# A change to a kernel

A Trainium2 kernel in Tile. Each change is traced through the code before it is run; then its result is given, and at the end why.

## The inputs

From the reference program:

~~~python
D_MODEL = 1024
BATCH = 1
SEQ = 512
DEPTH = 2
GLA_HEADS = 4
GLA_DK = D_MODEL // 2 // GLA_HEADS
GLA_DV = D_MODEL // GLA_HEADS
GLA_GATE_RANK = 16
GLA_TAU = 16.0
GLA_CHUNK = 64
NSA_HEADS = 16
NSA_GROUPS = 4
NSA_HPG = NSA_HEADS // NSA_GROUPS
NSA_HEAD_DIM = D_MODEL // NSA_HEADS
CMP_BLOCK = 32
CMP_STRIDE = 16
CMP_HIDDEN = 256
SLC_BLOCK = 64
SLC_TOP_N = 16
WINDOW = 512
Q_BLOCK = 128
ROPE_THETA = 500000.0
ROT_DIM = NSA_HEAD_DIM // 4
N_EXPERTS = 16
N_EXPERT_GROUPS = 4
EXPERTS_PER_GROUP = N_EXPERTS // N_EXPERT_GROUPS
TOP_K = 2
D_FF_EXPERT = D_MODEL // 4
DN_ALPHA = (2 * DEPTH) ** 0.25
DN_BETA = (8 * DEPTH) ** -0.25
LN_EPS = 1e-5
NEG = -1e30
BIG = 1e30
N_GLA_LAYERS = (DEPTH + 1) // 2
N_NSA_LAYERS = DEPTH // 2
GLA_IN = 2 * GLA_HEADS * GLA_DK + 2 * GLA_HEADS * GLA_DV + GLA_GATE_RANK
NSA_IN = NSA_HEADS * NSA_HEAD_DIM + 6 * NSA_GROUPS * NSA_HEAD_DIM + 3 * NSA_HEADS
kernel_name = 'hybrid_gla_nsa_moe_deepnorm'
_drawn_inputs = setup_inputs
def setup_inputs(seed: int = 0) -> dict:
    key = jax.random.key(seed)
    ks = jax.random.split(key, 20)
    f32 = jnp.float32
    def nrm(k, shape, scale):
        return jax.random.normal(k, shape, f32) * scale
    D = D_MODEL
    nG, nN = N_GLA_LAYERS, N_NSA_LAYERS
    cmp_in = CMP_BLOCK * NSA_HEAD_DIM
    return {
        'x': nrm(ks[0], (BATCH, SEQ, D), 1.0),
        'gla_w_in': nrm(ks[1], (nG, D, GLA_IN), D ** -0.5),
        'gla_w_gate_up': nrm(ks[2], (nG, GLA_GATE_RANK, GLA_HEADS * GLA_DK), GLA_GATE_RANK ** -0.5),
        'gla_b_gate': nrm(ks[3], (nG, GLA_HEADS * GLA_DK), 0.1),
        'gla_norm_g': 1.0 + nrm(ks[4], (nG, GLA_DV), 0.02),
        'gla_w_out': nrm(ks[5], (nG, GLA_HEADS * GLA_DV, D), DN_BETA * (GLA_HEADS * GLA_DV) ** -0.5),
        'nsa_w_in': nrm(ks[6], (nN, D, NSA_IN), D ** -0.5),
        'nsa_w_cmp_k1': nrm(ks[7], (nN, cmp_in, CMP_HIDDEN), cmp_in ** -0.5),
        'nsa_w_cmp_k2': nrm(ks[8], (nN, CMP_HIDDEN, NSA_HEAD_DIM), CMP_HIDDEN ** -0.5),
        'nsa_w_cmp_v1': nrm(ks[9], (nN, cmp_in, CMP_HIDDEN), cmp_in ** -0.5),
        'nsa_w_cmp_v2': nrm(ks[10], (nN, CMP_HIDDEN, NSA_HEAD_DIM), CMP_HIDDEN ** -0.5),
        'nsa_cmp_pe': nrm(ks[11], (nN, CMP_BLOCK, NSA_HEAD_DIM), 0.1),
        'nsa_w_out': nrm(ks[12], (nN, NSA_HEADS * NSA_HEAD_DIM, D), DN_BETA * (NSA_HEADS * NSA_HEAD_DIM) ** -0.5),
        'moe_w_router': nrm(ks[13], (D, N_EXPERTS), D ** -0.5),
        'moe_b_router': nrm(ks[14], (N_EXPERTS,), 0.01),
        'moe_w_gate': nrm(ks[15], (DEPTH, N_EXPERTS, D, D_FF_EXPERT), D ** -0.5),
        'moe_w_up': nrm(ks[16], (DEPTH, N_EXPERTS, D, D_FF_EXPERT), D ** -0.5),
        'moe_w_down': nrm(ks[17], (DEPTH, N_EXPERTS, D_FF_EXPERT, D), DN_BETA * D_FF_EXPERT ** -0.5),
        'ln_g': 1.0 + nrm(ks[18], (DEPTH, 2, D), 0.02),
        'ln_b': nrm(ks[19], (DEPTH, 2, D), 0.02),
    }
def setup_inputs(seed=0):
    import zlib
    import numpy as np
    out = dict(_drawn_inputs(seed))
    spreads = {}
    factors = {'gla_norm_g': 4.232, 'nsa_cmp_pe': 5.331}
    for name, (base, spread) in spreads.items():
        noise = np.random.default_rng([zlib.crc32(name.encode()), seed]).standard_normal(out[name].shape)
        drawn = base * np.exp(spread * noise) if base else spread * noise
        out[name] = __import__('jax').numpy.asarray(drawn.astype(out[name].dtype))
    for name, factor in factors.items():
        out[name] = (out[name] * factor).astype(out[name].dtype)
    return out
~~~

## The kernel

This version passes the check below. Parts that the changes do not touch are left out, as marked.

~~~python
import math
from contextlib import ExitStack, contextmanager
import concourse.bass as bass
import concourse.tile as tile
from concourse import mybir
from concourse._compat import with_exitstack
from concourse.masks import make_identity
F32 = mybir.dt.float32
F16 = mybir.dt.float16
BF16 = mybir.dt.bfloat16
I32 = mybir.dt.int32
U8 = mybir.dt.uint8
AF = mybir.ActivationFunctionType
OP = mybir.AluOpType
AX = mybir.AxisListType
P = 128
D = 1024
KT = 8
NT = 4
S = 512
WS = 64.0
IWS = 1.0 / WS
ALPHA = 4 ** 0.25
EPS = 1e-5
NE = 16
CAP = 96
# ... lines 27 to 33 stand in the diff
NHL = 4
HS = 16.0
NEG = -1e30
class Trunk:
    def __init__(self, ctx, tc, a, out):
        self.ctx, self.tc, self.nc, self.a, self.out = ctx, tc, tc.nc, a, out
        pool = lambda name, bufs, **kw: ctx.enter_context(tc.tile_pool(name=name, bufs=bufs, **kw))
        self.cst = pool("cst", 1)
        self.wp = pool("wp", 1)
        self.xp = pool("xp", 1)
        self.ps = pool("ps", 8, space=bass.MemoryType.PSUM)
# ... lines 45 to 51 stand in the diff
        old = self.ph, self.big, self.na2
        with self.tc.tile_pool(name=name, bufs=1, reuse_waits="tile") as p:
            self.ph = p
            if na2:
                self.big, self.na2 = p, na2
            yield
        self.ph, self.big, self.na2 = old
# ... lines 59 to 69 stand in the diff
    def bank(self, dt=F32):
        return self.ps.tile([P, 512] if dt == F32 else [P, 1024], dt, name="bank", tag="bank")
    def xtile(self, name):
        return self.xp.tile([P, D], F32, name=name, tag="x", bufs=5)
    def A2(self, name="A2"):
        return self.big.tile([P, D], F32, name=name, tag="A2", bufs=self.na2)
    def xt_tile(self, name="xt"):
        return self.xp.tile([P, 2, KT, P], F16, name=name, tag="T", bufs=5)
    def tmp(self, shape, dt, tag, bufs=2):
        return self.ph.tile(shape, dt, name=tag, tag=tag, bufs=bufs)
# ... lines 80 to 93 left out
    def bcast(self, name, row, n, pool=None, tag=None):
        t = (pool or self.cst).tile([P, n], F32, name=tag or name, tag=tag or name)
        self.nc.sync.dma_start(t, bass.AP(tensor=row.tensor, offset=row.offset, ap=[[0, P], [1, n]]))
        return t
    def ln_params(self, i):
        r = []
        for n in ("lng", "lnb"):
            row = self.a[n][i:i + 1]
            t = self.ph.tile([P, D], F32, name=n, tag="ln", bufs=2)
# ... lines 103 to 122 stand in the diff
        hl = self.const([P, 2, n], F16, name)
        nc.scalar.activation(hl[:, 0], src, AF.Copy, scale=scale)
        nc.vector.scalar_tensor_tensor(hl[:, 1], src, scale, hl[:, 0], op0=OP.mult, op1=OP.subtract)
        return hl
    def hilo(self, hi, lo, src):
        self.nc.scalar.activation(hi, src, AF.Copy)
        self.nc.vector.tensor_sub(lo, src, hi)
# ... lines 130 to 138 left out
        ps = self.bank()
# ... lines 140 to 145 left out
    def proj_moving(self, out, w, xt):
        nc = self.nc
        for k in range(KT):
            s = slice(k * 256, (k + 1) * 256)
            nc.tensor.matmul(out, xt[0][:, k], w[0][:, s], start=(k == 0), stop=False)
            nc.tensor.matmul(out, xt[0][:, k], w[1][:, s], start=False, stop=False)
            nc.tensor.matmul(out, xt[1][:, k], w[0][:, s], start=False, stop=(k == KT - 1))
    def load_x(self):
        nc, a = self.nc, self.a
        xT = [self.ph.tile([P, KT, S], F16, name=f"xT{i}", tag="xT", bufs=2) for i in range(2)]
        for k in range(0, KT, 2):
            st = self.wp.tile([P, 2048], F32, name="wst", tag="wst", bufs=NST)
# ... lines 158 to 166 left out
    def transpose_split(self, src, name):
        nc = self.nc
        xt = self.xt_tile(name)
        for half in range(2):
            ps = self.bank()
            for j in range(4):
                k = half * 4 + j
                nc.tensor.transpose(ps[:, j * P:(j + 1) * P], src[:, k * P:(k + 1) * P], self.identf)
            v = ps.rearrange("p (k t) -> p k t", k=4)
            self.hilo(xt[:, 0, half * 4:half * 4 + 4], xt[:, 1, half * 4:half * 4 + 4], v)
        return [xt[:, 0], xt[:, 1]]
    def rsqrt(self, v, n, name):
        nc = self.nc
        t = self.tmp([P, 3, n], F32, "rsq" + name, 2)
        y, u = t[:, 0], t[:, 1]
        nc.vector.tensor_scalar(u.bitcast(I32), v.bitcast(I32), 1, None, op0=OP.logical_shift_right)
        nc.vector.tensor_scalar(y.bitcast(I32), u.bitcast(I32), -1.0, float(0x5F3759DF), op0=OP.mult, op1=OP.add)
        for _ in range(3):
            nc.vector.scalar_tensor_tensor(u, y, -0.5, y, op0=OP.mult, op1=OP.mult)
# ... lines 186 to 224 stand in the diff
        xt = self.xT[t] = self.transpose_split(self.x[t], f"xt{t}")
        o = self.bank()[:, :NE]
        for k in range(KT):
            s = slice(k * NE, (k + 1) * NE)
# ... lines 229 to 235 stand in the diff
        W = a["gla_in"]
        wl = self.split_small(sm["gl"], KT * 16, "wl")
        wgu = self.const([16, 512], F32, "wgu")
        nc.sync.dma_start(wgu, a["gla_gu"])
        ps = self.bank()
        for k in range(KT):
            s = slice(k * 16, (k + 1) * 16)
            nc.tensor.matmul(ps[:16], wl[:, 0, s], xT[0][:, k, :], start=(k == 0), stop=False)
            nc.tensor.matmul(ps[:16], wl[:, 0, s], xT[1][:, k, :], start=False, stop=False)
            nc.tensor.matmul(ps[:16], wl[:, 1, s], xT[0][:, k, :], start=False, stop=(k == KT - 1))
# ... lines 246 to 287 left out
        q2, k2T, dec, PT = [None] * 4, [None] * 4, [], [None] * 4
# ... lines 289 to 363 left out
    def gla_out(self, q2, k2T, dec, PT, v, gr):
        nc = self.nc
        st = [None] * 4
        def heads(p):
# ... lines 368 to 371 left out
            for h in range(4):
                hs = slice(h * 256, (h + 1) * 256)
# ... lines 374 to 395 left out
            for h in range(4):
                hs = slice(h * 256, (h + 1) * 256)
# ... lines 398 to 411 left out
    def moe_consts(self):
        nc = self.nc
        ws = self.small["wr"]
# ... lines 415 to 430 left out
        self.before = self.const([P, P], F16, "before")
        nc.vector.tensor_scalar(self.before, jp, 0.0, None, op0=OP.is_gt)
        self.yslots = self.dr.tile([SLOTS, D], F32, name="yslots")
# ... lines 434 to 436 left out
    def route(self):
        nc = self.nc
        T = lambda shape, name, dt=F32: self.tmp(shape, dt, "rt_" + name, 1)
        V = nc.vector
        s = self.rs
        V.tensor_scalar(s, s, 0.5, 0.5, op0=OP.mult, op1=OP.add)
# ... lines 443 to 453 left out
        V.tensor_tensor(t2, t2, t3, op=OP.max)
# ... lines 455 to 469 left out
        V.tensor_scalar(pen, ing1, 1.0, 1e30, op0=OP.subtract, op1=OP.mult)
# ... lines 471 to 474 left out
        oh = T([P, 2, NT, NE], "oh")
        first_max(mb, self.erank, NE, oh[:, 0], "a")
        V.scalar_tensor_tensor(mb, oh[:, 0], -2e30, mb, op0=OP.mult, op1=OP.add)
        first_max(mb, self.erank, NE, oh[:, 1], "b")
        o16 = T([P, NT, NE], "o16", F16)
        V.tensor_add(o16, oh[:, 0], oh[:, 1])
        pp = self.bank()
        for t in range(NT):
            for u in range(t + 1):
                nc.tensor.matmul(pp[:, t * NE:(t + 1) * NE], self.before if u == t else self.ones, o16[:, u],
                                 start=(u == 0), stop=(u == t))
        pc = pp[:, NT * NE:(NT + 1) * NE]
        for u in range(NT):
            nc.tensor.matmul(pc, self.ones, o16[:, u], start=(u == 0), stop=(u == NT - 1))
# ... lines 489 to 495 stand in the diff
        o2 = oh.rearrange("p c t e -> p c (t e)")
        V.tensor_mul(pr, o2, ov.rearrange("p t e -> p (t e)")[:, None, :].to_broadcast([P, 2, NT * NE]))
        sl = self.tmp([P, 2 * NT], F32, "rt_sl", 1)
        V.tensor_reduce(sl, pr.rearrange("p c (t e) -> p (c t) e", e=NE), axis=AX.X, op=OP.add)
        gi = self.tmp([P, 2 * NT], I32, "rt_gi", 2)
        V.tensor_scalar(gi, sl, float(SLOTS - 1), None, op0=OP.min)
        cm = self.tmp([P, 1], F32, "rt_cm", 1)
        V.tensor_reduce(cm, pc, axis=AX.X, op=OP.max)
        ci = self.tmp([P, 1], I32, "rt_ci", 2)
        V.tensor_copy(ci, cm)
        V.tensor_mul(pr, o2, s.rearrange("p t e -> p (t e)")[:, None, :].to_broadcast([P, 2, NT * NE]))
        gw = self.tmp([P, 2, NT], F32, "rt_gw", 2)
        V.tensor_reduce(gw.rearrange("p c t -> p (c t)"), pr.rearrange("p c (t e) -> p (c t) e", e=NE),
                        axis=AX.X, op=OP.add)
        sm = T([P, NT], "sm")
        V.tensor_add(sm, gw[:, 0], gw[:, 1])
        V.reciprocal(sm, sm)
        V.tensor_mul(gw, gw, sm[:, None, :].to_broadcast([P, 2, NT]))
        V.tensor_scalar(gw, gw, 1.0 / ALPHA, None, op0=OP.mult)
        gm = self.tmp([P, NT, NE], F32, "rt_gm", 2)
        V.tensor_mul(gm, oh[:, 0], gw[:, 0][:, :, None].to_broadcast([P, NT, NE]))
# ... lines 517 to 535 stand in the diff
            oh = self.tmp([P, NT, CAP], F16, "ohe", 3)
            for t in range(NT):
                nc.gpsimd.tensor_scalar(oh[:, t], self.icap, px[:, t, e:e + 1], None, op0=OP.is_equal)
            xh = self.tmp([P, 2, KT, CAP], F16, "xh", 2)
            for half in range(2):
                ps = self.bank()
                for j in range(4):
                    k = half * 4 + j
                    o = ps[:, j * CAP:(j + 1) * CAP]
                    for t in range(NT):
                        for i in range(2):
                            nc.tensor.matmul(o, xs[t][:, i, k * P:(k + 1) * P], oh[:, t], start=(t == 0 and i == 0),
# ... lines 548 to 560 stand in the diff
                    o = hp[:, (2 * i + fb) * CAP:(2 * i + fb + 1) * CAP]
                    for k in range(KT):
                        s = slice(k * 256 + fb * P, k * 256 + fb * P + P)
                        nc.tensor.matmul(o, w[0][:, s], xh[:, 0, k], start=(k == 0), stop=False)
                        nc.tensor.matmul(o, w[1][:, s], xh[:, 0, k], start=False, stop=False)
                        nc.tensor.matmul(o, w[0][:, s], xh[:, 1, k], start=False, stop=(k == KT - 1))
            sg = self.tmp([P, 2 * CAP], F32, "sg", 2)
            nc.scalar.activation(sg, hp[:, :2 * CAP], AF.Silu, scale=IWS)
            h = self.tmp([P, 2 * CAP], F32, "h", 2)
            nc.vector.scalar_tensor_tensor(h, hp[:, 2 * CAP:4 * CAP], HS * IWS, sg, op0=OP.mult, op1=OP.mult)
            hh = self.tmp([P, 2, 2, CAP], F16, "hh", 2)
            h3 = h.rearrange("p (f c) -> p f c", f=2)
# ... lines 573 to 578 stand in the diff
                for fb in range(2):
                    s = slice(fb * D + n * 512, fb * D + n * 512 + 512)
# ... lines 581 to 620 stand in the diff
                    ps = []
                    for w in (wg, wu):
                        b = self.bank()
                        for t in range(NT):
                            o = b[:, t * P:(t + 1) * P]
                            for k in range(KT):
                                s = slice(k * 256 + fb * P, k * 256 + fb * P + P)
                                nc.tensor.matmul(o, w[0][:, s], xT[t][0][:, k], start=(k == 0), stop=False)
                                nc.tensor.matmul(o, w[1][:, s], xT[t][0][:, k], start=False, stop=False)
                                nc.tensor.matmul(o, w[0][:, s], xT[t][1][:, k], start=False, stop=(k == KT - 1))
                        ps.append(b)
                    sg = self.A2("dsg")
                    nc.scalar.activation(sg[:, :S], ps[0], AF.Silu, scale=IWS)
                    nc.vector.scalar_tensor_tensor(sg[:, S:], ps[1], HS * IWS, sg[:, :S], op0=OP.mult, op1=OP.mult)
                    self.hilo(hh[:, 0, fb], hh[:, 1, fb], sg[:, S:])
                for t in range(NT):
                    ts = slice(t * P, (t + 1) * P)
                    for n in range(2):
                        py = self.bank()
                        for fb in range(2):
                            s = slice(fb * D + n * 512, fb * D + n * 512 + 512)
# ... lines 642 to 648 stand in the diff
        T = lambda shape, name, dt=BF16: self.tmp(shape, dt, name, 1)
        self.identb = T([P, P], "identb")
        nc.vector.tensor_copy(self.identb, self.identf)
# ... lines 652 to 677 left out
        nc.vector.tensor_add(x2, x2, w)
    def k_layout(self, kt, kf):
        nc = self.nc
# ... lines 681 to 700 stand in the diff
        rc = sm["rc"].rearrange("p (t d) -> p t d", t=NT)
        rs = sm["rs"].rearrange("p (t d) -> p t d", t=NT)
        ngw = self.split_small(sm["ng"], KT * 48, "ngs")
        kcA, kcB, vc = PT([P, P], "kcA"), PT([P, P], "kcB"), PT([P, 129], "vc")
        kA = [PT([P, 4, S], f"kA{b}") for b in range(2)]
        kB = [PT([P, 4, S], f"kB{b}") for b in range(2)]
        V = [[PT([P, 4, 129], f"V{b}{t}") for t in range(NT)] for b in range(2)]
        qA = [PT([P, NT, 4, P], f"qA{g}") for g in range(4)]
# ... lines 709 to 715 stand in the diff
            for t in range(NT):
                o = gb[:, t * 48:(t + 1) * 48]
                for k in range(KT):
                    s = slice(k * 48, (k + 1) * 48)
                    nc.tensor.matmul(o, xt[t][0][:, k], ngw[:, 0, s], start=(k == 0), stop=False)
                    nc.tensor.matmul(o, xt[t][0][:, k], ngw[:, 1, s], start=False, stop=False)
                    nc.tensor.matmul(o, xt[t][1][:, k], ngw[:, 0, s], start=False, stop=(k == KT - 1))
            g1 = gate.rearrange("p t h b -> p (t h b)")
            nc.scalar.activation(g1, gb[:, :NT * 48], AF.Tanh, scale=0.5 * IWS)
# ... lines 725 to 730 stand in the diff
                nc.scalar.activation(cf[:, :, 1], src, AF.Copy, scale=IWS)
                def post(j):
                    pt = self.bank()
                    for g in range(4):
                        nc.tensor.transpose(pt[:, g * P:(g + 1) * P], cf[:, j * 4 + g].rearrange("p a d -> p (a d)"),
                                            self.identf)
                    t = tp * 2 + j
                    for par in range(2):
                        r = slice(par * 64, par * 64 + 64)
                        sv = pt[r].rearrange("p (g c o e) -> p g c o e", g=4, o=8, e=2)[:, :, :, :, par]
                        dv = lambda i: pl[kind][r, i, :, 0:128].rearrange(
                            "p o (g c) -> p g c o", g=4)[:, :, t * 8:t * 8 + 8]
                        for g in range(4):
                            nc.scalar.copy(dv(0)[:, g], sv[:, g])
                            nc.vector.tensor_sub(dv(1)[:, g], sv[:, g], dv(0)[:, g])
# ... lines 746 to 748 left out
        def compress(kind, b, w):
            p = pl[kind]
            if b == 0:
                pe = sm["pe"].rearrange("p (s o) -> p o s", s=2)
                nc.scalar.copy(p[:, 0, :, 128:130], pe)
                nc.vector.tensor_sub(p[:, 1, :, 128:130], pe, p[:, 0, :, 128:130])
                hm[kind] = T([P, 2, 2, P], "hm" + kind), self.split_small(sm["w2" + kind], 128, "w2" + kind)
            h, w2 = hm[kind]
            o = self.bank()[:, :129]
            for j in range(16):
                ws = slice(j * P, (j + 1) * P)
                rhs = [p[:, i, j % 8, j // 8:j // 8 + 129] for i in range(2)]
                nc.tensor.matmul(o, w[0][:, ws], rhs[0], start=(j == 0), stop=False)
                nc.tensor.matmul(o, w[0][:, ws], rhs[1], start=False, stop=False)
                nc.tensor.matmul(o, w[1][:, ws], rhs[0], start=False, stop=(j == 15))
            bias = T([P, 1], "cb", F32, 2)
            nc.vector.tensor_scalar(bias, o[:, 128:129], IWS, None, op0=OP.mult)
            hx = T([P, 2, P], "hx", F32, 2)
            nc.vector.tensor_scalar(hx[:, 0], o[:, 0:128], IWS, bias, op0=OP.mult, op1=OP.add)
            nc.scalar.activation(hx[:, 1], hx[:, 0], AF.Tanh, scale=0.5)
            nc.vector.scalar_tensor_tensor(hx[:, 0], hx[:, 1], 1.0, hx[:, 0], op0=OP.add, op1=OP.mult)
            self.hilo(h[:, b, 0], h[:, b, 1], hx[:, 0])
            if b == 1:
                self.later(lambda: compress2(kind))
        def compress2(kind):
            h, w2 = hm[kind]
            po = self.bank()[:, :64]
            for b in range(2):
                ws = slice(b * 64, (b + 1) * 64)
# ... lines 778 to 792 left out
            def post():
                pt = self.bank(F16)
                nc.tensor.transpose(pt[:, 0:128], kt[:, 0:128], self.ident)
# ... lines 796 to 801 stand in the diff
            def evac(tp, ps):
                kf = T([P, 2, 4, 64], "kf", F32, 2)
                nc.scalar.activation(flat(kf), flat(ps), AF.Copy, scale=IWS)
                self.rope(kf, bc(rc, tp), bc(rs, tp), [P, 2, 4, 8])
                kt = PE([P, 8, 198], "kt")
# ... lines 807 to 809 left out
                def post(i, n):
                    pt = self.bank(F16)
                    for jh in range(8):
                        nc.tensor.transpose(pt[:n, jh * P:(jh + 1) * P], kt[:, jh, i * 128:i * 128 + n], self.ident)
                    dst = (kA, kB)[i][b][:n, :, tp * 256:(tp + 1) * 256].rearrange("p g (j k) -> p g j k", j=2)
                    src = pt[:n].rearrange("p (j g k) -> p g j k", j=2, g=4)
                    if i == 0:
                        nc.scalar.copy(dst, src)
                    else:
                        nc.vector.tensor_copy(dst, src)
# ... lines 820 to 831 left out
        def evac_q(g):
            def evac(tp, ps):
# ... lines 834 to 836 left out
                nc.scalar.activation(flat(qf), flat(ps), AF.Copy, scale=IWS / 8)
                self.rope(qf, bc(rc, tp), bc(rs, tp), [P, 2, 4, 8])
                for j in range(2):
                    qt = QT[g][:, tp * 2 + j]
                    nc.scalar.copy(qt[:, :, 64:128], qf[:, j])
                    nc.vector.tensor_sub(qt[:, :, 0:64], qf[:, j], qt[:, :, 64:128])
                def post():
                    pt = self.bank(F16)
                    for j in range(2):
                        for h in range(4):
                            nc.tensor.transpose(pt[:, (j * 4 + h) * P:(j * 4 + h + 1) * P],
# ... lines 848 to 854 stand in the diff
            mm = T([P, 3, NT, 4], "mm", F32, 2)
            def cmp():
                mc = self.bank()
# ... lines 858 to 861 left out
                        c = (t * 4 + h) * 32
                        nc.tensor.matmul(mc[:, c:c + 32], qA[g][:, t, h], kcA[:, g * 32:(g + 1) * 32], start=False,
                                         stop=(t == 3 and h == 3), skip_group_check=True)
# ... lines 865 to 874 stand in the diff
                        nc.tensor.matmul(o, qA[g][:, t, h0 + i], kA[b][:, g, :n], start=True, stop=False)
                        nc.tensor.matmul(o[:, n - P:], self.identb, self.mq, start=False, stop=True)
                    nc.vector.tensor_reduce(mm[:, b, t, h0:h0 + hb], sc[:, :hb * n].rearrange("p (h n) -> p h n", h=hb),
                                            axis=AX.X, op=OP.max)
            def fin():
                mt = QT[g][:, :, :, 128:134].rearrange("p t h (b e) -> p b t h e", b=3)
                nc.vector.tensor_scalar(mt[:, :, :, :, 0], mm, -1.0, None, op0=OP.mult)
                nc.vector.scalar_tensor_tensor(mt[:, :, :, :, 1], mm, -1.0, mt[:, :, :, :, 0], op0=OP.mult,
                                               op1=OP.subtract)
            def post(tp):
                pt = self.bank(F16)
                for j in range(2):
                    for h in range(4):
# ... lines 888 to 900 stand in the diff
            for j in range(2):
# ... lines 902 to 921 stand in the diff
        return kcA, kcB, vc, kA, kB, V, qA, qB, gate
    def nsa_attn(self, T, kcA, kcB, vc, kA, kB, V, qA, qB, gate):
        nc = self.nc
# ... lines 925 to 927 left out
        def split(hi, lo, src, diag):
# ... lines 929 to 935 left out
        def cmp_scores(t):
# ... lines 937 to 939 left out
            for g in range(4):
                gs = slice(g * 32, (g + 1) * 32)
# ... lines 942 to 950 left out
        def scores(t, g, b):
            ph = self.wp.tile([P, 4, 2, S], F16, name="ph", tag="wst", bufs=NST)
            for j in range(t, -1, -1):
                st = self.bank()
# ... lines 955 to 965 left out
        def pv(t, g, b, ph):
            ob = self.bank()
            for h in range(4):
                hs = slice(h * P, (h + 1) * P)
# ... lines 970 to 975 left out
        def cmp_pv(g, pch):
            gs = slice(g * 32, (g + 1) * 32)
            ob = self.bank()
            for h in range(4):
                hs = slice(h * P, (h + 1) * P)
# ... lines 981 to 1000 left out
        order = [(t, g, b) for t in (3, 2, 1, 0) for g in range(4) for b in range(2)]
# ... lines 1002 to 1030 left out
def trunk_kernel(ctx: ExitStack, tc: tile.TileContext, a, out, stage=99):
# ... lines 1032 to 1035 left out
    for layer in range(2):
        if layer == 0:
            with m.phase("gla", 8):
                with m.phase("glap"):
                    g = m.gla(m.load_x())
                with m.phase("glao"):
                    m.out_proj_begin([m.load_unit(a["gla_out"][u]) for u in range(4)], *m.ln_params(0))
                    m.gla_out(*g)
        else:
# ... lines 1045 to 1055 stand in the diff
def layout(inputs):
    import numpy as np
    f = {k: np.ascontiguousarray(np.asarray(v)) for k, v in inputs.items()}
# ... lines 1059 to 1063 left out
    gw = f["gla_w_in"][0]
    nw = f["nsa_w_in"][0]
    x = f["x"][0]
    half = 8
# ... lines 1068 to 1082 left out
    wg, wu, wd = f["moe_w_gate"], f["moe_w_up"], f["moe_w_down"]
# ... lines 1084 to 1106 left out
~~~

## The check

Each version is built for the chip and then run in the instruction-level simulator with its race detector on. The run must end, and the outputs must be finite and agree with the reference within bounds. A version can fail by a data race, a semaphore race, a deadlock, NaN or inf, wrong values, a read of memory that it has not written, or a refusal by the build. The simulator fills memory that was never written with NaN and refuses most reads of bytes that still belong to an earlier tile. Tile gives a tile its slot at its first write; tiles of one tag take their slots in the order in which the code first writes them, while other ready work may be reordered; a deadlock over slots is found when the kernel is built.

## Change 1, to the kernel above

~~~diff
--- before.py
+++ after.py
@@ -27,7 +27,8 @@
 SLOTS = NE * CAP
 GTOP = 16.0
 NWX = 3
-PUMP = 4
+PUMP = 5
+NSA_FIRST = (4, 6, 8, 0)
 WCH = 2
 NB = 12
 NST = 3
@@ -45,7 +46,7 @@
         self.dr = pool("dr", 1, space=bass.MemoryType.DRAM)
         self.ph, self.big, self.na2 = None, None, 0
         self.wx, self.nwx, self.unit = None, 0, 0
-        self.queue = []
+        self.queue, self.lazy = [], []
         self.consts()
     @contextmanager
     def phase(self, name, na2=0):
@@ -59,11 +60,13 @@
     def later(self, *fns):
         self.queue.extend(fns)
     def pump(self, n=None):
-        n = len(self.queue) if n is None else min(n, len(self.queue))
+        for _ in range(len(self.queue)):
+            self.queue.pop(0)()
+        n = len(self.lazy) if n is None else min(n, len(self.lazy))
         for _ in range(n):
-            self.queue.pop(0)()
+            self.lazy.pop(0)()
     def drain(self):
-        while self.queue:
+        while self.queue or self.lazy:
             self.pump()
     def const(self, shape, dt, name):
         return self.cst.tile(shape, dt, name=name, tag=name)
@@ -103,20 +106,25 @@
             self.nc.sync.dma_start(t, bass.AP(tensor=row.tensor, offset=row.offset, ap=[[0, P], [1, D]]))
             r.append(t)
         return r
-    def load_unit(self, src):
-        nc = self.nc
+    def load_unit(self, src, after=(), wx=None):
+        nc, tc = self.nc, self.tc
         i = self.unit
         self.unit += 1
         st = self.wp.tile([P, 2048], F32, name="wst", tag="wst", bufs=NST)
         nc.sync.dma_start(st, src)
-        if self.wx is not None and i % (NHL + self.nwx) >= NHL:
+        if wx is None:
+            wx = self.wx is not None and i % (NHL + self.nwx) >= NHL
+        if wx:
             hl = self.wx.tile([P, 2, 2048], F16, name="whx", tag="whx", bufs=self.nwx)
         else:
             hl = self.wp.tile([P, 2, 2048], F16, name="whl", tag="whl", bufs=NHL)
-        for c in range(WCH):
-            s = slice(c * 2048 // WCH, (c + 1) * 2048 // WCH)
-            nc.scalar.activation(hl[:, 0, s], st[:, s], AF.Copy, scale=WS)
-            nc.vector.scalar_tensor_tensor(hl[:, 1, s], st[:, s], WS, hl[:, 0, s], op0=OP.mult, op1=OP.subtract)
+        with ExitStack() as order:
+            for ins in after:
+                order.enter_context(tc.issue_after(ins.ins))
+            for c in range(WCH):
+                s = slice(c * 2048 // WCH, (c + 1) * 2048 // WCH)
+                nc.scalar.activation(hl[:, 0, s], st[:, s], AF.Copy, scale=WS)
+                nc.vector.scalar_tensor_tensor(hl[:, 1, s], st[:, s], WS, hl[:, 0, s], op0=OP.mult, op1=OP.subtract)
         return hl[:, 0], hl[:, 1]
     def split_small(self, src, n, name, scale=WS):
         nc = self.nc
@@ -186,39 +194,45 @@
             nc.vector.tensor_mul(u, u, v)
             nc.vector.scalar_tensor_tensor(y, u, 1.5, y, op0=OP.add, op1=OP.mult)
         return y
-    def layer_norm(self, r, sums, lng, lnb, t):
-        nc = self.nc
+    def ln_stats(self, r, half):
+        if half == 0:
+            self.bn = self.tmp([P, 2, 6], F32, "bn", 4)
+        self.nc.vector.bn_stats(self.bn[:, half], r[:, half * 512:half * 512 + 512])
+    def layer_norm(self, r, lng, lnb):
+        nc = self.nc
+        V = nc.vector
         st = self.tmp([P, 6], F32, "lnst", 4)
-        if len(sums) == 2:
-            nc.vector.tensor_scalar(st[:, 0:1], sums[0], sums[1], -1.0 / D, op0=OP.add, op1=OP.mult)
-        else:
-            nc.vector.tensor_scalar(st[:, 0:1], sums[0], -1.0 / D, None, op0=OP.mult)
-        junk = self.tmp([P, D], F16, "junk", 1)
-        nc.scalar.activation(junk, r, AF.Square, bias=st[:, 0:1], accum_out=st[:, 1:2])
-        nc.vector.tensor_scalar(st[:, 2:3], st[:, 1:2], 1.0 / D, EPS / (ALPHA * ALPHA), op0=OP.mult, op1=OP.add)
-        y = self.rsqrt(st[:, 2:3], 1, "l")
-        nc.vector.scalar_tensor_tensor(r, r, st[:, 0:1], lng, op0=OP.add, op1=OP.mult)
-        nc.vector.scalar_tensor_tensor(r, r, y, lnb, op0=OP.mult, op1=OP.add)
-        return r
+        mean, v, u, z = st[:, 0:1], st[:, 2:3], st[:, 3:4], st[:, 4:5]
+        V.bn_aggr(st[:, 0:2], self.bn.rearrange("p a b -> p (a b)"))
+        V.tensor_scalar(v, st[:, 1:2], 2.0 ** 26, EPS / (ALPHA * ALPHA) * 2.0 ** 26, op0=OP.mult, op1=OP.add)
+        V.tensor_scalar(u.bitcast(I32), v.bitcast(I32), 1, None, op0=OP.logical_shift_right)
+        V.tensor_scalar(z.bitcast(I32), u.bitcast(I32), -1.0, float(0x5F3759DF) - 2.0 ** 31, op0=OP.mult, op1=OP.add)
+        for c in (3.0, 12.0, 768.0):
+            V.tensor_scalar(u, v, z, z, op0=OP.mult, op1=OP.mult)
+            V.scalar_tensor_tensor(z, u, c, z, op0=OP.subtract, op1=OP.mult)
+        for h in range(2):
+            s = slice(h * 512, h * 512 + 512)
+            V.scalar_tensor_tensor(r[:, s], r[:, s], mean, lng[:, s], op0=OP.subtract, op1=OP.mult)
+            V.scalar_tensor_tensor(r[:, s], r[:, s], z, lnb[:, s], op0=OP.mult, op1=OP.add)
     def out_proj_begin(self, w, lng, lnb):
         self.op = w, lng, lnb
-        self.oT, self.xT, self.sums = [None] * NT, [None] * NT, [None] * NT
+        self.oT, self.xT = [None] * NT, [None] * NT
         self.rs = self.xp.tile([P, NT, NE], F32, name="rs", tag="rs", bufs=2)
     def out_proj(self, t, half):
         nc = self.nc
         w, lng, lnb = self.op
         if half == 0:
             self.r = self.xtile(f"r{t}")
-            self.sums[t] = self.tmp([P, 2], F32, "rsum", 4)
-        r, sums = self.r, self.sums[t]
+        r = self.r
         ps = self.bank()
         for u in range(2):
             self.proj_moving(ps[:, u * 256:(u + 1) * 256], w[half * 2 + u], self.oT[t])
         hs = slice(half * 512, half * 512 + 512)
-        nc.vector.scalar_tensor_tensor(r[:, hs], ps, IWS / ALPHA, self.x[t][:, hs], op0=OP.mult, op1=OP.add,
-                                       accum_out=sums[:, half:half + 1])
+        nc.vector.scalar_tensor_tensor(r[:, hs], ps, IWS / ALPHA, self.x[t][:, hs], op0=OP.mult, op1=OP.add)
+        self.ln_stats(r, half)
         if half == 1:
-            self.x[t] = self.layer_norm(r, [sums[:, 0:1], sums[:, 1:2]], lng, lnb, t)
+            self.layer_norm(r, lng, lnb)
+            self.x[t] = r
             self.later(lambda: self.finish(t))
     def finish(self, t):
         nc = self.nc
@@ -229,7 +243,7 @@
             nc.tensor.matmul(o, xt[0][:, k], self.wr[:, 0, s], start=(k == 0), stop=False)
             nc.tensor.matmul(o, xt[0][:, k], self.wr[:, 1, s], start=False, stop=False)
             nc.tensor.matmul(o, xt[1][:, k], self.wr[:, 0, s], start=False, stop=(k == KT - 1))
-        nc.scalar.activation(self.rs[:, t], o, AF.Tanh, scale=0.5 * IWS)
+        self.scored = nc.scalar.activation(self.rs[:, t], o, AF.Tanh, scale=0.5 * IWS)
     def gla(self, xT):
         nc, a = self.nc, self.a
         sm = self.small
@@ -489,7 +503,7 @@
         pos = pp[:, :NT * NE].rearrange("p (t e) -> p t e", t=NT)
         px = self.tmp([P, NT, NE], F32, "rt_px", 2)
         V.scalar_tensor_tensor(px, pos, 1.0, o16, op0=OP.add, op1=OP.mult)
-        V.tensor_scalar(px, px, -1.0, None, op0=OP.add)
+        self.routed = V.tensor_scalar(px, px, -1.0, None, op0=OP.add)
         ov = T([P, NT, NE], "ov")
         V.tensor_add(ov, px, self.ebase[:, None, :].to_broadcast([P, NT, NE]))
         pr = T([P, 2, NT * NE], "pr")
@@ -517,19 +531,28 @@
         g2 = T([P, NT, NE], "g2")
         V.tensor_mul(g2, oh[:, 1], gw[:, 1][:, :, None].to_broadcast([P, NT, NE]))
         V.tensor_add(gm, gm, g2)
-        return px, gi, gw, gm, ci
-    def moe(self, layer, xT, lng, lnb, last=False):
+        fit = T([P, 1], "fit")
+        V.tensor_scalar(fit, cm, float(CAP), None, op0=OP.is_le)
+        gs = T([P, NT, NE], "gs")
+        V.tensor_scalar(gs, gm, fit, None, op0=OP.mult)
+        gh = self.tmp([P, NT, NE, 2], F16, "rt_gh", 1)
+        V.tensor_copy(gh[..., 0], gs)
+        V.tensor_sub(gh[..., 1], gs, gh[..., 0])
+        return px, gi, gh, gm, ci
+    def moe(self, layer, xT, lng, lnb, prefetch=None):
         nc, a = self.nc, self.a
-        px, gi, gw, gm, ci = self.route()
+        px, gi, gh, gm, ci = self.route()
         xs = []
         for t in range(NT):
             v = self.tmp([P, 2, D], F16, "xs", NT)
-            self.hilo(v[:, 0], v[:, 1], self.x[t])
+            nc.scalar.activation(v[:, 0], self.x[t], AF.Copy)
+            nc.gpsimd.tensor_sub(v[:, 1], self.x[t], v[:, 0])
             xs.append(v)
         W, XH = {}, {}
         def load(e):
             if e < NE:
-                W[e] = [self.load_unit(a["moe"][layer, e, i]) for i in range(3)]
+                after = (self.routed, self.scored) if e == 1 else ()
+                W[e] = [self.load_unit(a["moe"][layer, e, i], after) for i in range(3)]
         def dispatch(e):
             if e >= NE:
                 return
@@ -548,13 +571,18 @@
                                              stop=(t == NT - 1 and i == 1))
                 v = ps[:, :4 * CAP].rearrange("p (k c) -> p k c", k=4)
                 self.hilo(xh[:, 0, half * 4:half * 4 + 4], xh[:, 1, half * 4:half * 4 + 4], v)
-            XH[e] = xh
+            o = ps[:CAP, 4 * CAP:4 * CAP + 2]
+            for t in range(NT):
+                nc.tensor.matmul(o, oh[:, t], gh[:, t, e], start=(t == 0), stop=(t == NT - 1))
+            g = self.tmp([P, 3], F32, "gslot", 2)
+            nc.scalar.activation(g[:CAP, 1:3], o, AF.Copy, scale=IWS / HS, accum_out=g[:CAP, 0:1])
+            XH[e] = xh, g[:CAP, 0:1]
         load(0)
         dispatch(0)
         load(1)
         for e in range(NE):
             wg, wu, wd = W.pop(e)
-            xh = XH.pop(e)
+            xh, gs = XH.pop(e)
             hp = self.bank()
             for i, w in enumerate((wg, wu)):
                 for fb in range(2):
@@ -573,6 +601,8 @@
             self.hilo(hh[:, 0], hh[:, 1], h3)
             dispatch(e + 1)
             load(e + 2)
+            if e == NE - 2 and prefetch:
+                prefetch()
             y = self.A2("y")
             for n in range(2):
                 py = self.bank()
@@ -581,40 +611,25 @@
                     nc.tensor.matmul(py[:CAP], hh[:, 0, fb], wd[0][:, s], start=(fb == 0), stop=False)
                     nc.tensor.matmul(py[:CAP], hh[:, 0, fb], wd[1][:, s], start=False, stop=False)
                     nc.tensor.matmul(py[:CAP], hh[:, 1, fb], wd[0][:, s], start=False, stop=(fb == 1))
-                nc.scalar.activation(y[:CAP, n * 512:(n + 1) * 512], py[:CAP], AF.Copy, scale=IWS / HS)
+                nc.scalar.activation(y[:CAP, n * 512:(n + 1) * 512], py[:CAP], AF.Copy, scale=gs)
             nc.sync.dma_start(self.yslots[e * CAP:(e + 1) * CAP, :], y[:CAP])
-        fs = []
+        for c, t in ((0, 0), (0, 1), (1, 0), (0, 2), (1, 1), (0, 3), (1, 2), (1, 3)):
+            j = c * NT + t
+            nc.gpsimd.indirect_dma_start(
+                out=self.x[t], out_offset=None, in_=self.yslots[:],
+                in_offset=bass.IndirectOffsetOnAxis(ap=gi[:, j:j + 1], axis=0), compute_op=OP.add)
+        self.dense_moe(layer, xT, gm, ci)
         for t in range(NT):
-            y = self.wp.tile([P, 2, D], F32, name="yg", tag="wst", bufs=NST)
-            for c in range(2):
-                j = c * NT + t
-                nc.gpsimd.indirect_dma_start(
-                    out=y[:, c], out_offset=None, in_=self.yslots[:],
-                    in_offset=bass.IndirectOffsetOnAxis(ap=gi[:, j:j + 1], axis=0))
-            f = self.A2("f")
-            nc.scalar.activation(f, y[:, 0], AF.Copy, scale=gw[:, 0, t:t + 1])
-            nc.vector.scalar_tensor_tensor(f, y[:, 1], gw[:, 1, t:t + 1], f, op0=OP.mult, op1=OP.add)
-            fs.append(f)
-        self.dense_moe(layer, xT, gm, ci, fs)
-        xo = []
-        for t in range(NT):
-            sums = self.tmp([P, 2], F32, "rsum", 4)
-            r = self.xtile(f"r{t}")
-            nc.vector.scalar_tensor_tensor(r, self.x[t], 1.0, fs[t], op0=OP.mult, op1=OP.add,
-                                           accum_out=sums[:, 0:1])
-            self.x[t] = self.layer_norm(r, [sums[:, 0:1]], lng, lnb, t)
-            if not last:
-                xo.append(self.transpose_split(self.x[t], f"xt{t}"))
-        return xo
-    def dense_moe(self, layer, xT, gm, ci, fs):
+            for half in range(2):
+                self.ln_stats(self.x[t], half)
+            self.layer_norm(self.x[t], lng, lnb)
+    def dense_moe(self, layer, xT, gm, ci):
         nc, tc, a = self.nc, self.tc, self.a
         load = nc.values_load(ci[0:1, 0:1], min_val=0, max_val=2 * S)
         with tc.If(load > CAP):
-            for t in range(NT):
-                nc.vector.memset(fs[t], 0.0)
             nc.vector.tensor_scalar(gm, gm, IWS / HS, None, op0=OP.mult)
             with tc.For_i(0, NE, 1) as e:
-                wg, wu, wd = (self.load_unit(a["moe"][layer, bass.ds(e, 1), i].rearrange("o p f -> (o p) f"))
+                wg, wu, wd = (self.load_unit(a["moe"][layer, bass.ds(e, 1), i].rearrange("o p f -> (o p) f"), wx=True)
                               for i in range(3))
                 hh = self.A2("dhh").bitcast(F16).rearrange("p (i f s) -> p i f s", i=2, f=2)
                 for fb in range(2):
@@ -642,7 +657,7 @@
                             nc.tensor.matmul(py, hh[:, 0, fb, ts], wd[0][:, s], start=(fb == 0), stop=False)
                             nc.tensor.matmul(py, hh[:, 0, fb, ts], wd[1][:, s], start=False, stop=False)
                             nc.tensor.matmul(py, hh[:, 1, fb, ts], wd[0][:, s], start=False, stop=(fb == 1))
-                        f = fs[t][:, n * 512:(n + 1) * 512]
+                        f = self.x[t][:, n * 512:(n + 1) * 512]
                         nc.vector.scalar_tensor_tensor(f, py, gm[:, t, bass.ds(e, 1)], f, op0=OP.mult, op1=OP.add)
     def nsa_consts(self):
         nc = self.nc
@@ -681,20 +696,20 @@
         nc.scalar.copy(kt[..., 0:64], kf)
         nc.vector.tensor_copy(kt[..., 64:128], kt[..., 0:64])
         nc.vector.tensor_sub(kt[..., 128:192], kf, kt[..., 0:64])
-    def nsa(self, xt):
+    def nsa(self, first):
         nc, a = self.nc, self.a
         self.nsa_consts()
         base = self.ph
         T = lambda shape, name, dt=F16, bufs=1: self.tmp(shape, dt, name, bufs)
         PT = lambda shape, name, dt=F16: base.tile(shape, dt, name=name, tag=name, bufs=1)
         with self.phase("nsap"):
-            n = self.nsa_proj(xt, T, PT)
+            n = self.nsa_proj(first, T, PT)
             self.drain()
         with self.phase("nsaa", 2):
             self.out_proj_begin([self.load_unit(a["nsa_out"][u]) for u in range(4)], *self.ln_params(2))
             self.nsa_attn(T, *n)
         return self.xT
-    def nsa_proj(self, xt, T, PT):
+    def nsa_proj(self, first, T, PT):
         nc, a = self.nc, self.a
         sm = self.small
         W = a["nsa_in"]
@@ -709,7 +724,7 @@
         qB = [PT([P, NT, S], f"qB{g}") for g in range(4)]
         gate = PT([P, NT, 16, 3], "gate", F32)
         PE = lambda shape, name, dt=F16: self.ph.tile(shape, dt, name=name, tag="pe", bufs=5)
-        pl = {k: PE([P, 2, 8, 130], "pl" + k) for k in "kv"}
+        pl = {}
         flat = lambda v: v.rearrange("p j h d -> p (j h d)")
         def gates():
             gb = self.bank()
@@ -725,6 +740,8 @@
             nc.vector.tensor_scalar(g1, g1, 0.5, 0.5, op0=OP.mult, op1=OP.add)
         def evac_c(kind):
             def evac(tp, ps):
+                if tp == 0:
+                    pl[kind] = PE([P, 2, 8, 130], "pl" + kind)
                 cf = PE([P, 8, 2, 64], "cf", F32)
                 src = ps.rearrange("p j h d -> p (j h) d")
                 nc.scalar.activation(cf[:, :, 0], src, AF.Copy, scale=IWS)
@@ -796,6 +813,7 @@
                 nc.tensor.transpose(pt[:70, 128:256], kt[:, 128:198], self.ident)
                 nc.scalar.copy(kcA, pt[:, 0:128])
                 nc.scalar.copy(kcB[:70], pt[:70, 128:256])
+                maxima(0)
             self.later(post)
         bc = lambda t, tp: t[:, tp * 2:tp * 2 + 2][:, :, None, :].to_broadcast([P, 2, 4, 8])
         def evac_k(b):
@@ -848,7 +866,7 @@
                                                 QT[g][:, tp * 2 + j, h, 0:128], self.ident)
                     nc.scalar.copy(flat(qA[g][:, tp * 2:tp * 2 + 2]), pt)
                 self.later(post)
-                if tp == 1:
+                if tp == 1 and g:
                     maxima(g)
             return evac
         def maxima(g):
@@ -865,10 +883,10 @@
                 m = mm[:, 2].rearrange("p t h -> p (t h)")
                 nc.vector.tensor_reduce(m, mc.rearrange("p (a c) -> p a c", c=32), axis=AX.X, op=OP.max)
                 nc.vector.tensor_scalar(m, m, -30000.0, None, op0=OP.max)
-            def part(t, b):
+            def part(t, b, h1):
                 n = (t + 1) * P
                 hb = (4, 2, 1, 1)[t]
-                for h0 in range(0, 4, hb):
+                for h0 in range(h1, h1 + (4, 4, 2, 2)[t], hb):
                     sc = self.bank()
                     for i in range(hb):
                         o = sc[:, i * n:(i + 1) * n]
@@ -888,13 +906,13 @@
                         c = (j * 4 + h) * P
                         nc.tensor.transpose(pt[:70, c:c + P], QT[g][:, tp * 2 + j, h, 64:134], self.ident)
                 nc.scalar.copy(qB[g][:70, tp * 2:tp * 2 + 2].rearrange("p t q -> p (t q)"), pt[:70])
-            self.later(cmp)
+            self.lazy.append(cmp)
             for t in range(NT):
                 for b in range(2):
-                    self.later(lambda t=t, b=b: part(t, b))
-            self.later(fin, lambda: post(0), lambda: post(1))
-        steps = [("c", "k", 4), ("c", "v", 5), ("k", 0, 6), ("v", 0, 7), ("k", 1, 8), ("v", 1, 9)]
-        steps += [("q", g, g) for g in range(4)]
+                    for h1 in range(0, 4, (4, 4, 2, 2)[t]):
+                        self.lazy.append(lambda t=t, b=b, h1=h1: part(t, b, h1))
+            self.lazy.extend((fin, lambda: post(0), lambda: post(1)))
+        steps = [("c", "k"), ("k", 0), ("k", 1), ("q", 0)]
         evacs = {"c": evac_c, "k": evac_k, "v": evac_v, "q": evac_q}
         def project(kind, arg, w, tp):
             ps = self.bank()
@@ -902,20 +920,31 @@
                 self.proj_moving(ps[:, j * 256:(j + 1) * 256], w, xt[tp * 2 + j])
             self.pump(PUMP)
             evacs[kind](arg)(tp, ps.rearrange("p (j h d) -> p j h d", j=2, d=64))
-        ws = [self.load_unit(W[steps[i][2]]) for i in range(4)]
+        ws = first
+        xt = [None] * NT
         for tp in range(2):
+            ps = [self.bank() for _ in range(4)]
+            for j in range(2):
+                t = tp * 2 + j
+                xt[t] = self.transpose_split(self.x[t], f"xt{t}")
+                for i in range(4):
+                    self.proj_moving(ps[i][:, j * 256:(j + 1) * 256], ws[i], xt[t])
+                    if j == 0:
+                        self.pump(PUMP)
             for i in range(4):
-                project(steps[i][0], steps[i][1], ws[i], tp)
-        srcs = [a["ck1"][0], a["ck1"][1], W[8], a["cv1"][0], a["cv1"][1], W[9]] + [W[g] for g in range(4)]
-        run = [("k", 0), ("k", 1), steps[4], ("v", 0), ("v", 1)] + steps[5:]
+                evacs[steps[i][0]](steps[i][1])(tp, ps[i].rearrange("p (j h d) -> p j h d", j=2, d=64))
+        srcs = [a["ck1"][0], a["ck1"][1], W[1], W[2], W[3], W[5], W[7], W[9], a["cv1"][0], a["cv1"][1]]
+        run = [("ck", 0), ("ck", 1), ("q", 1), ("q", 2), ("q", 3), ("c", "v"), ("v", 0), ("v", 1), ("cv", 0), ("cv", 1)]
         ws = [self.load_unit(srcs[i]) for i in range(2)]
         gates()
         for i, r in enumerate(run):
             if i + 2 < len(srcs):
                 ws.append(self.load_unit(srcs[i + 2]))
-            if len(r) == 2:
-                self.pump()
-                compress(*r, ws[i])
+            if r[0] in ("ck", "cv"):
+                if i == 0:
+                    self.pump()
+                compress(r[0][1], r[1], ws[i])
+                self.pump(PUMP)
             else:
                 for tp in range(2):
                     project(r[0], r[1], ws[i], tp)
@@ -1045,11 +1074,14 @@
             if stage < 2:
                 break
             with m.phase("nsa"):
-                m.nsa(m.xT)
+                m.nsa(first)
         if stage >= 2 * layer + 1:
             with m.phase(f"moe{layer}", 6), tc.tile_pool(name=f"wx{layer}", bufs=1, reuse_waits="tile") as wx:
                 m.wx, m.nwx = wx, NWX
-                m.xT = m.moe(layer, m.xT, *m.ln_params(2 * layer + 1), last=bool(layer))
+                def prefetch():
+                    first.extend(m.load_unit(a["nsa_in"][u], wx=False) for u in NSA_FIRST)
+                first = []
+                m.moe(layer, m.xT, *m.ln_params(2 * layer + 1), prefetch=None if layer else prefetch)
                 m.wx = None
     for t in range(NT):
         nc.sync.dma_start(out[t * P:(t + 1) * P, :], m.x[t])
~~~

### Trace

1. The hunks in order.
   - Constants: `PUMP` 5, `NSA_FIRST`.
   - `pump`/`drain`: all of `queue`, then n of a second list `lazy`.
   - `load_unit`: `after` (order edges) and `wx` (pool choice); tags `wst`, `whl`, `whx`.
   - `ln_stats`/`layer_norm`: `bn` [P,2,6], `lnst` [P,6], in place on `r`.
   - `out_proj`: `rsum` goes. `finish` and `route` keep instruction handles.
   - `route`: `fit`, `gs`, `gh` (fp16 hi/lo of the gates).
   - `moe`: GpSimd subtract into `xs`; a gate matmul into columns 384:386 of the dispatch bank; `gslot`; prefetch; gathers that accumulate into `self.x[t]`.
   - `dense_moe`: accumulates into `self.x[t]`, loads through `whx`.
   - `nsa_proj`: four banks open per `tp`, `pl` made late, steps reordered, `maxima(0)` moved.
   - `trunk_kernel`: `first` and the `prefetch` closure.

2. Does the sign trick in `layer_norm` give the right root? For variance near 1, v is near 2^26, bits 0x4C800000 = 1283457024, shifted 641728512. The next line gives -641728512 - 550020641 = -1191749153, inside int32. As bits it is the usual guess with the sign bit set, so z = -y0. With c = 3: (v·y² - 3)(-y) = 2·y1. With c = 12: (4v·y1² - 12)·2·y1 = -16·y2. With c = 768: (256v·y2² - 768)(-16·y2) = 8192·y3. Since y3 is 2^-13/sqrt(var + eps), z is the positive reciprocal root. Rounding the integers through fp32 moves the guess by about 128 units, which three Newton steps absorb.

3. Operands there: `tensor_scalar(u, v, z, z, ...)` has two pointer scalars, both fp32, and the Trainium skill asks only that they share a dtype. Columns 0:2 come from `bn_aggr`, and 2, 3, 4 are each written before being read. `bn` is made at half 0 and read at half 1, as `self.r` is. The affine lines subtract the mean where the old ones added its negative. Whether `bn_aggr` accepts a flat [P,12] input is not printed; the statistics are two groups of six, which is what that view holds.

4. The gates. `gs` is `gm` times `fit`, so an overflow zeroes every gate and the sparse rows add finite zeros; `dense_moe` then uses the untouched `gm`. In the ordinary case each slot column of `oh` has at most one 1, so `o` is (hi, lo), and `accum_out=g[:CAP, 0:1]` is their sum times `IWS / HS`. The old path scaled y by `IWS / HS`, then by `gw`, which already holds 1/ALPHA. The product is the same.

5. Does `start=(t == 0)` on `ps[:CAP, 384:386]` spoil the columns before it? It clears the written-bits of the bank on quadrants 0 to 2, but not data, and all four groups there have had their `stop`. Bytes 1536 to 1544 stay in the 2 KiB bank. ACT and DVE still read columns 0:384 in `hilo`; Tile serialises same-bank accesses of two engines within a tensor. `gslot` has two slots: at e, `dispatch(e + 1)` makes the second while e's is still needed, and the third is first written in trip e+1, after e's y. Two are enough.

6. The accumulating gathers. x[0] is hit at positions 0 and 2, x[1] at 1 and 4, x[2] at 3 and 6, x[3] at 5 and 7. The Trainium skill warns that an accumulate loses another write landing between its read and its write, so queue order is not enough. Each pair has the same tile as `out`, a write-after-write that Tile tracks, and DMA completion is a processor in its clock. Earlier readers of x[t], the copy and `nc.gpsimd.tensor_sub`, are write-after-read edges. The sources are rows of `yslots`: 16 × 96 = 1536, all stored by the expert loop. Accumulate on the GpSimd queue is the legal place for it.

7. Slots of x: nothing new is allocated in `moe`, and the last readers of x[0] in the next `out_proj(0)` precede r1's need of a slot. Five slots hold four x and one r.

8. Prefetch at e = 14: four units with `wx=False` want all four `whl` slots, some held by experts 14 and 15. Can this lock? The readers in expert 15 do not depend on the prefetched tiles, and its weights were written earlier in order, so the slots free themselves while other ready work proceeds. `wst` has three slots; the fourth staging tile waits for one cast. In `dense_moe` all four `whl` are then live, and `wx=True` sends its three units to the three `whx` slots, whose former holders have finished. The removed `yg` no longer competes for `wst`.

9. `issue_after` in `load(1)`: the handles precede in the trace, one on DVE and one on ACT. `scored` needs PE work of `finish`, `routed` needs `pp`; neither needs expert 1's weights. No cycle. `self.scored` exists because `rs` must already be written for `route`.

10. `nsa_proj` order. `first` is units 4, 6, 8, 0 for c-k, k0, k1, q0, matching the old indices. `srcs` against `run`: ck1, ck1, W1-W3, W5 for c-v, W7 and W9 for v0 and v1, cv1, cv1. All match. `xt` is filled for all t before `gates()`. Banks: 4 open plus 2 for `transpose_split`, leaving 2 for posts; each post copies out its own bank.

11. Is `maxima(0)` early? It is called in the post of the k compression, after `kcA`, with kA of both branches and qA[0] projected first; the i = 0 `pump()` flushed their posts. For g = 1, `lazy` items need qA[1]'s last post, which `pump` runs from `queue` first. Each maxima has 1 + 12 + 3 = 16 items. The `lazy` length goes 16 to 11 at q1 tp0, 6 at tp1, then +16; by c-v tp0 29 remain and maxima(1) has finished. The cv1 compression needs pl["v"], flushed by v0's pumps. `drain` finishes both lists.

12. Tag `pe`, five slots. Printed users in the first pass are pl-k, cf and two kt; at tp = 1 the earlier cf and kt were consumed by the first pump. The lines defining `QT` are left out; were they also in `pe`, the count would reach five, not six. The calls of `pump` in the gla and attention code are left out too; running queued closures sooner keeps their order.

13. Weighing: no fault follows from the printed lines. The riskiest new access is the pair of accumulating gathers into one x[t], closed by Tile's write-after-write tracking on the same `out` tile. Next come the `pe` slots and the `whl` prefetch, which both counted out. The forecast is that it passes.

Verdict before the run: it passes the check (chance of passing: 77 in 100).

### Result

The version passed the check.

## Why change 1 passed

A near version read memory that it had not written, or went out of bounds:

~~~text
RuntimeError: Attempt to read data for sbuf tensor plv_8566 (id: 533) accessed memory that's potentially conflicting with
  - QT_7877 (line 724, id: 509)
~~~

From that version to this one:

~~~diff
--- before.py
+++ after.py
@@ -47,5 +47,5 @@
         self.ph, self.big, self.na2 = None, None, 0
         self.wx, self.nwx, self.unit = None, 0, 0
-        self.queue = []
+        self.queue, self.lazy = [], []
         self.consts()
     @contextmanager
@@ -61,9 +61,11 @@
         self.queue.extend(fns)
     def pump(self, n=None):
-        n = len(self.queue) if n is None else min(n, len(self.queue))
+        for _ in range(len(self.queue)):
+            self.queue.pop(0)()
+        n = len(self.lazy) if n is None else min(n, len(self.lazy))
         for _ in range(n):
-            self.queue.pop(0)()
+            self.lazy.pop(0)()
     def drain(self):
-        while self.queue:
+        while self.queue or self.lazy:
             self.pump()
     def const(self, shape, dt, name):
@@ -905,10 +907,10 @@
                         nc.tensor.transpose(pt[:70, c:c + P], QT[g][:, tp * 2 + j, h, 64:134], self.ident)
                 nc.scalar.copy(qB[g][:70, tp * 2:tp * 2 + 2].rearrange("p t q -> p (t q)"), pt[:70])
-            self.later(cmp)
+            self.lazy.append(cmp)
             for t in range(NT):
                 for b in range(2):
                     for h1 in range(0, 4, (4, 4, 2, 2)[t]):
-                        self.later(lambda t=t, b=b, h1=h1: part(t, b, h1))
-            self.later(fin, lambda: post(0), lambda: post(1))
+                        self.lazy.append(lambda t=t, b=b, h1=h1: part(t, b, h1))
+            self.lazy.extend((fin, lambda: post(0), lambda: post(1)))
         steps = [("c", "k"), ("k", 0), ("k", 1), ("q", 0)]
         evacs = {"c": evac_c, "k": evac_k, "v": evac_v, "q": evac_q}
~~~

The easiest place to break is `compress("v", 0, ...)`, which reads `pl["v"]`; its main columns are written by the posts that `evac_c("v")` defers (the line that enqueues them is left out, but the two versions differ only in how deferred closures are queued and run, so a direct call would not have failed in one of them). Passing code empties `queue` first in every pump, `for _ in range(len(self.queue)):`, and only then takes n items from `lazy`, where the 16 items of each `maxima` sit. The pumps of c-v tp 1 and of ("v", 0) therefore write plv before ("cv", 0).

In the near version one FIFO held both, and `pump(PUMP)` popped five. Recounted, 40 older items stand before the c-v posts at c-v tp 0. Five more pumps run before ("cv", 0), popping 25, so 15 still precede them. `compress` then writes only columns 128:130, which gives plv its slot, and its matmuls read the rest. Those bytes still belonged to an earlier `QT`, as the message names; the shared tag "pe" is likely, since the lines making `QT` are left out.

The rule, from the code: a tile's deferred writer must be issued before its reader. The message confirms the refusal.

The trace in hindsight. Step 11 decided it: `pump` runs from `queue` first, and pl["v"] is "flushed by v0's pumps". Its counts recompute: 16 items, then 11, 6, and 29 left at c-v tp 0, with maxima(1) finished.

Step 7 names `out_proj(0)` and r1 as the next order, but the printed `order` of `nsa_attn` begins at t = 3, so the first r there is likely r3; its count of five slots does not rest on that. Step 13 ranked the accumulating gathers as riskiest, while the near version failed at the place step 11 closed.

Step 12 rested on left-out lines for `QT`; the message makes membership of "pe" likely, and its first-pass count of five then fits five slots. Step 3 left the flat `bn_aggr` input open; steps 6 and 8 closed the ordering of the gathers and the prefetch slots by argument alone. The pass settles these for build and simulator only; for the chip, not run.

To carry over. When deferred work is added to a FIFO that is drained a few items at a time, count the items ahead of each deferred writer against the pumps that run before its reader.
